# A change to a kernel

A Trainium2 kernel in Tile. Each change is traced through the code before it is run; then its result is given, and at the end why.

## The inputs

From the reference program:

~~~python
D_MODEL = 1024
BATCH = 1
SEQ = 1024
DEPTH = 2
DEC_BATCH = 1
DEC_SEQ = 64
PAST_LEN = 512
CHUNK = 64
N_MIXERS = 2
N_CONV_LAYERS = (DEPTH + 1) // 2
N_MLA_LAYERS = DEPTH // 2
CONV_WIDTH = 3
CONV_DIM = D_MODEL
N_HEADS = 16
QK_NOPE_DIM = 64
QK_ROPE_DIM = 32
V_HEAD_DIM = 64
QK_DIM = QK_NOPE_DIM + QK_ROPE_DIM
Q_LORA_RANK = 256
KV_LORA_RANK = 128
MLA_GATE_DIM = N_HEADS * V_HEAD_DIM
MLA_IN_DIM = Q_LORA_RANK + KV_LORA_RANK + QK_ROPE_DIM + MLA_GATE_DIM
ROPE_THETA = 10000.0
Q_BLOCK = 128
EPS = 1e-6
SM_SCALE = QK_DIM ** -0.5
NEG_INF = -1e30
kernel_name = "hybrid_shortconv_mla_stream_step"
_drawn_inputs = setup_inputs
def setup_inputs(seed: int = 0) -> dict:
    key = jax.random.key(seed)
    ks = jax.random.split(key, 20)
    f32 = jnp.float32
    def nrm(k, shape, scale):
        return jax.random.normal(k, shape, f32) * scale
    return {
        "x_prompt": nrm(ks[0], (BATCH, SEQ, D_MODEL), 1.0),
        "x_sample": nrm(ks[1], (DEC_BATCH, DEC_SEQ, D_MODEL), 1.0),
        "state_conv": nrm(ks[2], (N_CONV_LAYERS, DEC_BATCH, CONV_WIDTH - 1, CONV_DIM), 1.0),
        "cache_ckv": nrm(ks[3], (N_MLA_LAYERS, DEC_BATCH, PAST_LEN, KV_LORA_RANK), 1.0),
        "cache_krope": nrm(ks[4], (N_MLA_LAYERS, DEC_BATCH, PAST_LEN, QK_ROPE_DIM), 1.0),
        "norm_g": 1.0 + nrm(ks[5], (DEPTH, D_MODEL), 0.05),
        "final_norm_g": 1.0 + nrm(ks[6], (D_MODEL,), 0.05),
        "conv_w_in": nrm(ks[7], (N_CONV_LAYERS, D_MODEL, 4 * CONV_DIM), D_MODEL ** -0.5),
        "conv_w": nrm(ks[8], (N_CONV_LAYERS, CONV_WIDTH, CONV_DIM), CONV_WIDTH ** -0.5),
        "conv_w_out": nrm(ks[9], (N_CONV_LAYERS, CONV_DIM, D_MODEL), CONV_DIM ** -0.5),
        "mla_w_in": nrm(ks[10], (N_MLA_LAYERS, D_MODEL, MLA_IN_DIM), D_MODEL ** -0.5),
        "mla_q_norm_g": 1.0 + nrm(ks[11], (N_MLA_LAYERS, Q_LORA_RANK), 0.05),
        "mla_w_qb": nrm(ks[12], (N_MLA_LAYERS, Q_LORA_RANK, N_HEADS * QK_DIM), Q_LORA_RANK ** -0.5),
        "mla_kv_norm_g": 1.0 + nrm(ks[13], (N_MLA_LAYERS, KV_LORA_RANK), 0.05),
        "mla_w_kvb": nrm(ks[14], (N_MLA_LAYERS, KV_LORA_RANK, N_HEADS * (QK_NOPE_DIM + V_HEAD_DIM)), KV_LORA_RANK ** -0.5),
        "mla_w_out": nrm(ks[15], (N_MLA_LAYERS, MLA_GATE_DIM, D_MODEL), MLA_GATE_DIM ** -0.5),
    }
def setup_inputs(seed=0):
    import zlib
    import numpy as np
    out = dict(_drawn_inputs(seed))
    spreads = {}
    factors = {'cache_krope': 3.106, 'mla_q_norm_g': 8.0}
    for name, (base, spread) in spreads.items():
        noise = np.random.default_rng([zlib.crc32(name.encode()), seed]).standard_normal(out[name].shape)
        drawn = base * np.exp(spread * noise) if base else spread * noise
        out[name] = __import__('jax').numpy.asarray(drawn.astype(out[name].dtype))
    for name, factor in factors.items():
        out[name] = (out[name] * factor).astype(out[name].dtype)
    return out
~~~

## The kernel

This version passes the check below.

~~~python
from contextlib import ExitStack
import numpy as np
import concourse.bass as bass
import concourse.tile as tile
from concourse import mybir
from concourse.masks import make_identity
from concourse._compat import with_exitstack
F32 = mybir.dt.float32
F32R = mybir.dt.float32r
I32 = mybir.dt.int32
AF = mybir.ActivationFunctionType
ALU = mybir.AluOpType
AX = mybir.AxisListType
PSUM = bass.MemoryType.PSUM
D = 1024
SEQ = 1024
DEC = 64
PAST = 512
T = SEQ + DEC
P = 128
KD = D // P
H = 16
NOPE, ROPE, VD = 64, 32, 64
QKD = NOPE + ROPE
QL, KVL = 256, 128
EPS = 1e-6
SM_SCALE = QKD ** -0.5
KEYS_S = PAST + DEC
CH = 64
NQT = SEQ // P
MASK_ROWS = SEQ // P
C_ST, C_CW, C_NG, C_FG, C_QG, C_KG = 0, 16, 40, 56, 64, 66
N_SMALL = 67
def r32(ap):
    return ap.bitcast(F32)
@with_exitstack
def kernel_body(ctx, tc, xT, small, w1, w2, w3, w3r, wpair, wqr, wv, wkT, w4,
                       cacheT, cacheN, kropeT, cosT, sinT, qmask, kmask,
                       o_y, o_conv, o_ckv, o_kr):
    nc = tc.nc
    V, A, G, PE, SP = nc.vector, nc.scalar, nc.gpsimd, nc.tensor, nc.sync
    x1_d = nc.dram_tensor("x1_scratch", (KD, P, T), F32, kind="Internal").ap()
    qr_d = nc.dram_tensor("qr_scratch", (2, H, ROPE, T), F32, kind="Internal").ap()
    const = ctx.enter_context(tc.tile_pool(name="const", bufs=1))
    pool_ps = [tc.alloc_tile_pool(name="ps_a", bufs=1, space=PSUM)]
    wp = [tc.alloc_tile_pool(name="wpool", bufs=1, side="right")]
    cnt = [0]
    def nm(s):
        cnt[0] += 1
        return f"{s}_{cnt[0]}"
    banks = {"g": 8}
    def gps(tag="g"):
        return pool_ps[0].tile([P, 512], F32, tag=tag, name=nm(tag), bufs=banks[tag])
    def sps():
        return pool_ps[0].tile([P, 1024], F32, tag="s", name=nm("s"), bufs=banks["s"])
    def new_psum(name, **tags):
        pool_ps[0].release()
        pool_ps[0] = tc.alloc_tile_pool(name=name, bufs=1, space=PSUM, reuse_waits="tile")
        banks.clear()
        banks.update(tags)
    sm = const.tile([P, N_SMALL + 2], F32, name="sm")
    SP.dma_start(out=sm[:, :N_SMALL], in_=small)
    ident = const.tile([P, P], F32, name="ident")
    make_identity(nc, ident)
    ones = const.tile([P, P], F32, name="ones")
    V.memset(ones, 1.0)
    gq = sm[:, N_SMALL:N_SMALL + 2]
    V.tensor_scalar_mul(gq, sm[:, C_QG:C_QG + 2], SM_SCALE)
    WN = [1024]
    def load_w(src, n, view=None, into=None, lo_engine=None):
        raw = wp[0].tile([P, WN[0]], F32, tag="wraw", name=nm("wraw"), bufs=3)
        if into is None:
            hi = wp[0].tile([P, WN[0]], F32R, tag="whi", name=nm("whi"), bufs=2)
            lo = wp[0].tile([P, WN[0]], F32R, tag="wlo", name=nm("wlo"), bufs=2)
        else:
            hi, lo = into
        dst = raw[:, :n] if view is None else view(raw[:, :n])
        SP.dma_start(out=dst, in_=src)
        A.copy(out=hi[:, :n], in_=raw[:, :n])
        (lo_engine or G).tensor_sub(lo[:, :n], raw[:, :n], r32(hi[:, :n]))
        return hi, lo
    def mm(ps, lhsT, rhs, start, stop):
        PE.matmul(ps, lhsT, rhs, start=start, stop=stop)
    def gemm(ps, wh, wl, xh, xl, nk):
        for k in range(nk):
            mm(ps, wh(k), xh(k), k == 0, False)
            mm(ps, wh(k), xl(k), False, False)
            mm(ps, wl(k), xh(k), False, k == nk - 1)
    def rstd(accs, out, n, width, tag="g"):
        offs = list(range(0, width - P, P)) + [width - P]
        nb = len(offs)
        p_ = gps(tag)
        for j, o in enumerate(offs):
            for i, acc in enumerate(accs):
                mm(p_[:, j:j + 1], acc[:, o:o + P], ones[:, 0:1], i == 0, i == len(accs) - 1)
        v, y, t = (const.tile([P, 9], F32, tag=k, name=nm(k), bufs=1)[:, :nb] for k in ("rsv", "rsy", "rst"))
        V.tensor_scalar(v, p_[:, :nb], 1.0 / n, EPS, op0=ALU.mult, op1=ALU.add)
        V.tensor_scalar(t.bitcast(I32), v.bitcast(I32), 1, None, op0=ALU.logical_shift_right)
        V.tensor_scalar(y.bitcast(I32), t.bitcast(I32), -1.0, float(0x5F3759DF), op0=ALU.mult, op1=ALU.add)
        for _ in range(3):
            V.tensor_mul(t, y, y)
            V.scalar_tensor_tensor(t, t, -0.5, v, op0=ALU.mult, op1=ALU.mult)
            V.scalar_tensor_tensor(y, t, 1.5, y, op0=ALU.add, op1=ALU.mult)
        return lambda: spread(y, offs, out, width, tag)
    def spread(y, offs, out, width, tag):
        nb = len(offs)
        for j0 in range(0, nb, 4):
            p_ = gps(tag)
            b0 = offs[j0]
            for j in range(j0, min(j0 + 4, nb)):
                dg = const.tile([P, P], F32, tag="dg", name=nm("dg"), bufs=2)
                V.tensor_scalar_mul(dg, ident, y[:, j:j + 1])
                o = offs[j] - b0
                mm(p_[:, o:o + P], ones, dg, True, True)
            b1 = min(b0 + 512, width)
            A.copy(out=out[:, b0:b1], in_=p_[:, :b1 - b0])
    CHK = [(0, 384), (384, 768), (768, T)]
    pX = tc.alloc_tile_pool(name="pX", bufs=1, side="right")
    XH = pX.tile([P, KD, T], F32R, name="XH")
    XL = pX.tile([P, KD, T], F32R, name="XL")
    p1 = tc.alloc_tile_pool(name="p1", bufs=1)
    YH = p1.tile([P, KD, T], F32R, name="YH")
    YL = p1.tile([P, KD, T], F32R, name="YL")
    rb = p1.tile([P, T], F32, name="rb")
    rb2 = p1.tile([P, T], F32, name="rb2")
    nconv = p1.tile([P, KD, 4], F32, name="nconv")
    def load_x(c):
        c0, c1 = CHK[c]
        n = c1 - c0
        for k in range(KD):
            s = p1.tile([P, 384], F32, tag="xst", name=nm("xst"), bufs=4)
            SP.dma_start(out=s[:, :n], in_=xT[k][:, c0:c1])
            g = sm[:, C_NG + k:C_NG + k + 1]
            A.activation(out=XH[:, k, c0:c1], in_=s[:, :n], func=AF.Copy, scale=g)
            V.scalar_tensor_tensor(XL[:, k, c0:c1], s[:, :n], g, r32(XH[:, k, c0:c1]), op0=ALU.mult, op1=ALU.subtract)
            if k == 0:
                A.activation(out=rb[:, c0:c1], in_=s[:, :n], func=AF.Square)
            else:
                q = p1.tile([P, 384], F32, tag="tA", name=nm("sq"), bufs=2)
                A.activation(out=q[:, :n], in_=s[:, :n], func=AF.Square)
                V.tensor_add(rb[:, c0:c1], rb[:, c0:c1], q[:, :n])
    def finish_x(c):
        c0, c1 = CHK[c]
        end = rstd([rb[:, c0:c1]], rb[:, c0:c1], D, c1 - c0)
        def rest():
            end()
            V.tensor_mul(rb2[:, c0:c1], rb[:, c0:c1], rb[:, c0:c1])
        return rest
    def conv_mm(c, W):
        c0, c1 = CHK[c]
        n = c1 - c0
        wh, wl = W
        ps_ = gps()
        gemm(ps_[:, :n],
             lambda k: wh[:, k * P:(k + 1) * P], lambda k: wl[:, k * P:(k + 1) * P],
             lambda k: XH[:, k, c0:c1], lambda k: XL[:, k, c0:c1], KD)
        return ps_
    def conv_evac(ct, u, zt, part, c, ps_):
        c0, c1 = CHK[c]
        n = c1 - c0
        segs = [(c0, c1)] if c1 <= SEQ else [(c0, SEQ), (SEQ, T)]
        if part == 1:
            for s0, s1 in segs:
                o = 2 if s1 <= SEQ else 4
                V.tensor_mul(u[:, s0 + o:s1 + o], ps_[:, s0 - c0:s1 - c0], rb2[:, s0:s1])
        elif part == 2:
            for s0, s1 in segs:
                o = 2 if s1 <= SEQ else 4
                V.tensor_mul(u[:, s0 + o:s1 + o], ps_[:, s0 - c0:s1 - c0], u[:, s0 + o:s1 + o])
            if c == 2:
                V.tensor_copy(nconv[:, ct, 0:2], u[:, SEQ:SEQ + 2])
                V.tensor_copy(nconv[:, ct, 2:4], u[:, T + 2:T + 4])
        elif part == 3:
            z = p1.tile([P, 384], F32, tag="tZ", name=nm("z"), bufs=3)
            zt[c] = z
            V.tensor_mul(z[:, :n], ps_[:, :n], rb[:, c0:c1])
            A.activation(out=z[:, :n], in_=z[:, :n], func=AF.Silu)
            G.tensor_mul(z[:, :n], z[:, :n], rb[:, c0:c1])
        else:
            z = zt[c]
            cv = p1.tile([P, 384], F32, tag="tC", name=nm("cv"), bufs=2)
            V.tensor_mul(z[:, :n], ps_[:, :n], z[:, :n])
            cw = [sm[:, C_CW + j * 8 + ct:C_CW + j * 8 + ct + 1] for j in range(3)]
            for s0, s1 in segs:
                o = 0 if s1 <= SEQ else 2
                a0, a1 = s0 - c0, s1 - c0
                A.activation(out=cv[:, a0:a1], in_=u[:, s0 + o:s1 + o], func=AF.Copy, scale=cw[0])
                for j in (1, 2):
                    V.scalar_tensor_tensor(cv[:, a0:a1], u[:, s0 + o + j:s1 + o + j], cw[j], cv[:, a0:a1], op0=ALU.mult, op1=ALU.add)
            V.tensor_mul(cv[:, :n], cv[:, :n], z[:, :n])
            A.copy(out=YH[:, ct, c0:c1], in_=cv[:, :n])
            G.tensor_sub(YL[:, ct, c0:c1], cv[:, :n], r32(YH[:, ct, c0:c1]))
    PARTS = [1, 2, 3, 0]
    for ct in range(KD):
        u = p1.tile([P, SEQ + DEC + 4], F32, tag="u", name=nm("u"), bufs=2)
        V.memset(u[:, 0:2], 0.0)
        V.tensor_copy(u[:, SEQ + 2:SEQ + 4], sm[:, C_ST:C_ST + 16].rearrange("p (r t) -> p t r", r=2)[:, ct, :])
        zt = {}
        if ct == 0:
            W = {}
            for c in range(3):
                for pi, part in enumerate(PARTS):
                    if c == 0:
                        into = None if pi < 2 else (YH[:, 4 + pi, :1024], YL[:, 4 + pi, :1024])
                        W[part] = load_w(w1[ct][part], 1024, into=into)
                    if pi == 0:
                        load_x(c)
                        held = []
                    held.append((part, conv_mm(c, W[part])))
                    if pi == 0:
                        end = finish_x(c)
                    if pi == 2:
                        end()
                        for part_, ps_ in held:
                            conv_evac(ct, u, zt, part_, c, ps_)
                    if pi == 3:
                        conv_evac(ct, u, zt, part, c, held[-1][1])
        else:
            for part in PARTS:
                W = load_w(w1[ct][part], 1024)
                for c in range(3):
                    conv_evac(ct, u, zt, part, c, conv_mm(c, W))
    SP.dma_start(out=o_conv, in_=nconv.rearrange("p a b -> p (a b)"))
    acc1 = const.tile([P, T], F32, name="acc1")
    for dt in range(KD):
        wh, wl = load_w(w2[dt], 1024)
        xr = p1.tile([P, T + 4], F32, tag="u", name=nm("xr"), bufs=2)
        SP.dma_start(out=xr[:, :T], in_=xT[dt])
        g = sm[:, C_NG + 8 + dt:C_NG + 9 + dt]
        for c, (c0, c1) in enumerate(CHK):
            n = c1 - c0
            ps = gps()
            gemm(ps[:, :n],
                 lambda k: wh[:, k * P:(k + 1) * P], lambda k: wl[:, k * P:(k + 1) * P],
                 lambda k: YH[:, k, c0:c1], lambda k: YL[:, k, c0:c1], KD)
            V.tensor_add(xr[:, c0:c1], ps[:, :n], xr[:, c0:c1])
            A.activation(out=XH[:, dt, c0:c1], in_=xr[:, c0:c1], func=AF.Copy, scale=g)
            V.scalar_tensor_tensor(XL[:, dt, c0:c1], xr[:, c0:c1], g, r32(XH[:, dt, c0:c1]), op0=ALU.mult, op1=ALU.subtract)
            if dt == 0:
                A.activation(out=acc1[:, c0:c1], in_=xr[:, c0:c1], func=AF.Square)
            else:
                q = p1.tile([P, 384], F32, tag="tA", name=nm("sq"), bufs=2)
                A.activation(out=q[:, :n], in_=xr[:, c0:c1], func=AF.Square)
                V.tensor_add(acc1[:, c0:c1], acc1[:, c0:c1], q[:, :n])
        SP.dma_start(out=x1_d[dt], in_=xr[:, :T])
    p1.release()
    new_psum("ps_b", z=2, g=2, s=2)
    ZQ, ZS = 1, (1, 1, 2, 1, 1, 1)
    pz = tc.alloc_tile_pool(name="pz", bufs=1, reuse_waits="tile")
    SZ = pz.tile([P, KD, T], F32, name="SZ")
    pq = tc.alloc_tile_pool(name="pq", bufs=1, reuse_waits="tile")
    QNH = pq.tile([P, 2, SEQ], F32R, name="QNH")
    QNL = pq.tile([P, 2, SEQ], F32R, name="QNL")
    CKH = pq.tile([P, SEQ], F32R, name="CKH")
    CKL = pq.tile([P, SEQ], F32R, name="CKL")
    KR = pq.tile([P, SEQ], F32R, name="KR")
    KR64 = slice(64, 96)
    p3 = tc.alloc_tile_pool(name="p3", bufs=1, reuse_waits="tile")
    QNS = p3.tile([P, 2, 2, DEC], F32R, name="QNS")
    CSH = p3.tile([P, KEYS_S], F32R, name="CSH")
    CSL = p3.tile([P, KEYS_S], F32R, name="CSL")
    CNH = p3.tile([P, 5, P], F32R, name="CNH")
    CNL = p3.tile([P, 5, P], F32R, name="CNL")
    KSR = p3.tile([96, KEYS_S], F32R, name="KSR")
    QSR = p3.tile([96, H, DEC], F32R, name="QSR")
    p3t = tc.alloc_tile_pool(name="p3t", bufs=1, reuse_waits="tile")
    cosb, sinb = SZ[:, 6, :], SZ[:, 7, :]
    ql = [SZ[:, 2, :], SZ[:, 3, :], SZ[:, 4, :]]
    kr = SZ[0:ROPE, 5, :]
    kall = SZ[ROPE:2 * ROPE, 5, :KEYS_S]
    SP.dma_start(out=cosb, in_=cosT)
    SP.dma_start(out=sinb, in_=sinT)
    SHUF = [(i + 16) % 32 for i in range(32)]
    r1 = acc1
    def xg(ps, wh, wl, c0, c1):
        gemm(ps, lambda k: wh[:, k * P:(k + 1) * P], lambda k: wl[:, k * P:(k + 1) * P],
             lambda k: XH[:, k, c0:c1], lambda k: XL[:, k, c0:c1], KD)
    def split(hi, lo, src):
        A.copy(out=hi, in_=src)
        V.tensor_sub(lo, src, r32(hi))
    def z_stream():
        W = {0: load_w(w3[3], 1024)}
        for f in range(KD):
            wh, wl = W.pop(f)
            for c, (c0, c1) in enumerate(CHK):
                ps = gps("z")[:, :c1 - c0]
                for k in range(KD):
                    ws = slice(k * P, (k + 1) * P)
                    mm(ps, wh[:, ws], XH[:, k, c0:c1], k == 0, False)
                    mm(ps, wh[:, ws], XL[:, k, c0:c1], False, False)
                    mm(ps, wl[:, ws], XH[:, k, c0:c1], False, k == KD - 1)
                    if k == KD // 2 - 1:
                        yield
                if c == 0 and f + 1 < KD:
                    W[f + 1] = load_w(w3[4 + f], 1024)
                V.tensor_mul(SZ[:, f, c0:c1], ps, r1[:, c0:c1])
                yield
    zs = z_stream()
    def Z(n):
        for _ in range(n):
            next(zs, None)
    end = rstd([acc1], r1, D, T)
    lat = {}
    def latent_mm(f, c):
        c0, c1 = CHK[c]
        if c == 0:
            lat[f] = load_w(w3[f], 1024)
        ps = gps("z")[:, :c1 - c0]
        xg(ps, *lat[f], c0, c1)
        return ps
    def latent_evac(f, c, ps):
        c0, c1 = CHK[c]
        V.tensor_mul(ql[f][:, c0:c1], ps, r1[:, c0:c1])
    held = [latent_mm(0, 0), latent_mm(0, 1)]
    end()
    for c in range(2):
        latent_evac(0, c, held[c])
    latent_evac(0, 2, latent_mm(0, 2))
    for c in range(3):
        latent_evac(1, c, latent_mm(1, c))
    aq = SZ[:, 5, :]
    bq = p3t.tile([P, T], F32, name="bq")
    A.activation(out=aq, in_=ql[0], func=AF.Square)
    A.activation(out=bq, in_=ql[1], func=AF.Square)
    latent_evac(2, 0, latent_mm(2, 0))
    end = rstd([aq, bq], aq, QL, T)
    for c in (1, 2):
        latent_evac(2, c, latent_mm(2, c))
    end()
    for f in range(2):
        V.scalar_tensor_tensor(ql[f], ql[f], gq[:, f:f + 1], aq, op0=ALU.mult, op1=ALU.mult)
        split(QNS[:, f, 0, :], QNS[:, f, 1, :], ql[f][:, SEQ:])
    A.activation(out=bq, in_=ql[2], func=AF.Square)
    wr = wp[0].tile([P, 1024], F32, tag="wraw", name="wr_raw", bufs=3)
    SP.dma_start(out=wr[:, :KD * ROPE], in_=w3r)
    wrs = wp[0].tile([P, 1024], F32R, tag="whi", name="wrs", bufs=2)
    wr3 = wr[:, :KD * ROPE].rearrange("p (k f) -> p k f", f=ROPE)
    wrs3 = wrs[:, :KD * 2 * ROPE].rearrange("p (k f) -> p k f", f=2 * ROPE)
    split(wrs3[:, :, 0:ROPE], wrs3[:, :, ROPE:2 * ROPE], wr3)
    for c, (c0, c1) in enumerate(CHK):
        n = c1 - c0
        ps = gps("z")
        for k in range(KD):
            mm(ps[:2 * ROPE, :n], wrs3[:, k, :], XH[:, k, c0:c1], k == 0, False)
            mm(ps[:2 * ROPE, :n], wrs3[:, k, :], XL[:, k, c0:c1], False, k == KD - 1)
        t1 = p3t.tile([P, 512], F32, tag="qt1", name=nm("kt1"), bufs=2)[:ROPE]
        t2 = p3t.tile([P, 512], F32, tag="qt2", name=nm("kt2"), bufs=2)[:ROPE]
        A.copy(out=t1[:, :n], in_=ps[ROPE:2 * ROPE, :n])
        V.tensor_add(t1[:, :n], ps[:ROPE, :n], t1[:, :n])
        V.tensor_mul(t1[:, :n], t1[:, :n], r1[:ROPE, c0:c1])
        V.stream_shuffle(t2[:, :n], t1[:, :n], SHUF)
        V.tensor_mul(t2[:, :n], t2[:, :n], sinb[:ROPE, c0:c1])
        V.tensor_mul(t1[:, :n], t1[:, :n], cosb[:ROPE, c0:c1])
        V.tensor_add(kr[:, c0:c1], t1[:, :n], t2[:, :n])
        if c == 0:
            for f in range(2):
                split(QNH[:, f, :], QNL[:, f, :], ql[f][:, :SEQ])
    end = rstd([bq], bq, KVL, T)
    SP.dma_start(out=o_kr, in_=kr)
    split(KR[0:32, :], KR[32:64, :], kr[:, :SEQ])
    def q_rope(g, c):
        c0, c1 = [(0, 512), (512, 1024), (1024, T)][c]
        n = c1 - c0
        if c != 1:
            raw = wp[0].tile([P, 1024], F32, tag="wraw", name=nm("wraw"), bufs=3)
            wh = p3t.tile([P, 256], F32R, tag="wqh", name=nm("wqh"), bufs=2)
            wl = p3t.tile([P, 256], F32R, tag="wql", name=nm("wql"), bufs=2)
            SP.dma_start(out=raw[:, :256], in_=wqr[:, g * 256:(g + 1) * 256])
            split(wh, wl, raw[:, :256])
            lat["q"] = wh, wl
        wh, wl = lat["q"]
        ps = gps()
        if c < 2:
            xh, xl = (lambda k: QNH[:, k, c0:c1]), (lambda k: QNL[:, k, c0:c1])
        else:
            xh, xl = (lambda k: QNS[:, k, 0, :]), (lambda k: QNS[:, k, 1, :])
        gemm(ps[:, :n], lambda k: wh[:, k * P:(k + 1) * P], lambda k: wl[:, k * P:(k + 1) * P], xh, xl, 2)
        t1 = p3t.tile([P, 512], F32, tag="qt1", name=nm("qt1"), bufs=2)
        t2 = p3t.tile([P, 512], F32, tag="qt2", name=nm("qt2"), bufs=2)
        V.stream_shuffle(t2[:, :n], ps[:, :n], SHUF)
        V.tensor_mul(t1[:, :n], ps[:, :n], cosb[:, c0:c1])
        G.tensor_mul(t2[:, :n], t2[:, :n], sinb[:, c0:c1])
        V.tensor_add(t1[:, :n], t1[:, :n], t2[:, :n])
        qh = p3t.tile([P, 512], F32R, tag="qrh", name=nm("qrh"), bufs=2)
        qlo = p3t.tile([P, 512], F32R, tag="qrl", name=nm("qrl"), bufs=1)
        A.copy(out=qh[:, :n], in_=t1[:, :n])
        G.tensor_sub(qlo[:, :n], t1[:, :n], r32(qh[:, :n]))
        for s, t in ((0, qh), (1, qlo)):
            SP.dma_start(out=qr_d[s, 4 * g:4 * g + 4, :, c0:c1].rearrange("h r t -> (h r) t"), in_=r32(t[:, :n]))
    for g in range(4):
        q_rope(g, 2)
        Z(1)
    for s, rows in ((0, slice(0, 32)), (1, slice(32, 64)), (0, slice(64, 96))):
        SP.dma_start(out=r32(QSR[rows]), in_=qr_d[s, :, :, SEQ:].rearrange("h r t -> r h t"))
    end()
    V.scalar_tensor_tensor(ql[2], ql[2], sm[:, C_KG:C_KG + 1], bq, op0=ALU.mult, op1=ALU.mult)
    split(CKH, CKL, ql[2][:, :SEQ])
    SP.dma_start(out=o_ckv, in_=ql[2])
    SP.dma_start(out=kall[:, :PAST], in_=kropeT)
    V.tensor_copy(kall[:, PAST:], kr[:, SEQ:])
    A.copy(out=KSR[0:32, :], in_=kall)
    A.copy(out=KSR[32:64, :], in_=kall)
    V.tensor_sub(KSR[64:96, :], kall, r32(KSR[32:64, :]))
    craw = wp[0].tile([P, 1024], F32, tag="wraw", name="craw", bufs=3)
    SP.dma_start(out=craw[:, :PAST], in_=cacheT)
    SP.dma_start(out=craw[:, PAST:], in_=cacheN)
    A.copy(out=CSH[:, :PAST], in_=craw[:, :PAST])
    G.tensor_sub(CSL[:, :PAST], craw[:, :PAST], r32(CSH[:, :PAST]))
    cn3 = craw[:, PAST:].rearrange("p (j f) -> p j f", f=P)
    A.copy(out=CNH[:, 0:4, :], in_=cn3)
    G.tensor_sub(CNL[:, 0:4, :], cn3, r32(CNH[:, 0:4, :]))
    split(CSH[:, PAST:], CSL[:, PAST:], ql[2][:, SEQ:])
    for g in range(4):
        for c in range(2):
            q_rope(g, c)
            Z(ZQ)
    ps = gps()
    PE.transpose(out=ps[:DEC, :P], in_=ql[2][:, SEQ:], identity=ident)
    split(CNH[:DEC, 4, :], CNL[:DEC, 4, :], ps[:DEC, :P])
    p3t.release()
    pS = tc.alloc_tile_pool(name="pS", bufs=1, reuse_waits="tile")
    def softmax(S3, n, Pt, rows=P):
        st = const.tile([P, 4], F32, tag="st", name=nm("st"), bufs=4)
        V.tensor_reduce(out=st[:, 0:1], in_=S3, axis=AX.XY, op=ALU.max, negate=True)
        A.activation(out=Pt, in_=S3, func=AF.Exp, bias=st[:, 0:1], accum_out=st[:, 1:2])
        V.reciprocal(st[:, 2:3], st[:, 1:2])
        G.tensor_scalar(Pt, Pt, st[:, 2:3], 1.0, op0=ALU.mult, op1=ALU.mult)
    PSH = pS.tile([P, 5, 2 * P], F32R, name="PSH")
    PSL = pS.tile([P, 5, 2 * P], F32R, name="PSL")
    os_ = const.tile([P, 8, DEC], F32, name="os_")
    def add_halves(out, ps3):
        A.copy(out=out, in_=ps3[:, :, 1, :])
        V.tensor_add(out, ps3[:, :, 0, :], out)
    def sample_q(half):
        wh, wl = load_w(wpair[4 * half:4 * half + 4, :, 0:256].rearrange("h p f -> p h f"), 1024,
                        lambda t: t.rearrange("p (h f) -> p h f", f=256))
        ps = gps()
        for j in range(4):
            for k in range(2):
                rhs = QNS[:, k].rearrange("p a t -> p (a t)")
                o = j * 256 + k * P
                mm(ps[:, j * P:(j + 1) * P], wh[:, o:o + P], rhs, k == 0, False)
                mm(ps[:, j * P:(j + 1) * P], wl[:, o:o + P], rhs, False, k == 1)
        t = pS.tile([P, 4, DEC], F32, tag="qt", name=nm("qst"))
        add_halves(t, ps.rearrange("p (j a t) -> p j a t", a=2, t=DEC))
        QS = pS.tile([P, 4, 2, DEC], F32R, tag="QS", name=nm("QS"))
        split(QS[:, :, 0, :], QS[:, :, 1, :], t)
        return QS
    def sample_quarter(qd, QS):
        raw = wp[0].tile([P, 1024], F32, tag="wraw", name=nm("wraw"), bufs=3)
        wsh = pS.tile([P, 2, 256], F32R, tag="wsh", name=nm("wsh"))
        wsl = pS.tile([P, 2, 256], F32R, tag="wsl", name=nm("wsl"))
        raw = raw[:, :512].rearrange("p (a f) -> p a f", a=2)
        for a, src in enumerate((wkT, wv)):
            SP.dma_start(out=raw[:, a, :], in_=src[:, qd * 256:(qd + 1) * 256])
        A.copy(out=wsh, in_=raw)
        G.tensor_sub(wsl, raw, r32(wsh))
        wkh, wkl, wvh, wvl = wsh[:, 0, :], wsl[:, 0, :], wsh[:, 1, :], wsl[:, 1, :]
        Z(ZS[0])
        pp = [gps(), gps()]
        for j in range(4):
            h = 4 * qd + j
            pr, rows = (h // 2) % 4, slice(64 * (h % 2), 64 * (h % 2) + 64)
            rhs = QS[rows, pr].rearrange("p a t -> p (a t)")
            o = pp[h % 2][:, (j // 2) * P:(j // 2 + 1) * P]
            mm(o, wkh[rows, (pr % 2) * P:(pr % 2 + 1) * P], rhs, True, False)
            mm(o, wkl[rows, (pr % 2) * P:(pr % 2 + 1) * P], rhs, False, True)
        t = pS.tile([P, 4, DEC], F32, tag="qt", name=nm("qat"))
        t2 = t.rearrange("p (j r) t -> p r j t", r=2)
        for r in range(2):
            add_halves(t2[:, r], pp[r][:, :256].rearrange("p (j a t) -> p j a t", a=2, t=DEC))
        QAH = pS.tile([P, 4, DEC], F32R, tag="qh", name=nm("QAH"))
        QAL = pS.tile([P, 4, DEC], F32R, tag="ql", name=nm("QAL"))
        split(QAH, QAL, t)
        Z(ZS[1])
        nk = KEYS_S // 2
        Pts = []
        for g in range(2):
            S = sps()
            qah = QAH[:, 2 * g:2 * g + 2, :].rearrange("p h t -> p (h t)")
            qal = QAL[:, 2 * g:2 * g + 2, :].rearrange("p h t -> p (h t)")
            qr = QSR[:, 4 * qd + 2 * g:4 * qd + 2 * g + 2, :].rearrange("p h t -> p (h t)")
            for b in range(2):
                o = S[:, b * 512:b * 512 + nk]
                ks = slice(b * nk, (b + 1) * nk)
                mm(o, qah, CSH[:, ks], True, False)
                mm(o, qah, CSL[:, ks], False, False)
                mm(o, qal, CSH[:, ks], False, False)
                mm(o, qr, KSR[:, ks], False, True)
            Pt = pS.tile([P, KEYS_S], F32, tag="Ps", name=nm("Ps"), bufs=2)
            softmax(S.rearrange("p (b n) -> p b n", b=2)[:, :, :nk], nk, Pt)
            Pts.append(Pt)
        Z(ZS[2])
        for g in range(2):
            Pt = Pts[g]
            tp = gps()
            for j in range(4):
                PE.transpose(out=tp[:, j * P:(j + 1) * P], in_=Pt[:, j * P:(j + 1) * P], identity=ident)
            split(PSH[:, 0:4, g * P:(g + 1) * P], PSL[:, 0:4, g * P:(g + 1) * P], tp.rearrange("p (j q) -> p j q", q=P))
            tp = gps()
            PE.transpose(out=tp[:DEC, :P], in_=Pt[:, PAST:], identity=ident)
            split(PSH[:DEC, 4, g * P:(g + 1) * P], PSL[:DEC, 4, g * P:(g + 1) * P], tp[:DEC, :P])
            Z(ZS[3 + g])
        ps = gps()
        for j in range(5):
            r = slice(0, P if j < 4 else DEC)
            mm(ps[:, :256], CNH[r, j, :], PSH[r, j, :], j == 0, False)
            mm(ps[:, :256], CNH[r, j, :], PSL[r, j, :], False, False)
            mm(ps[:, :256], CNL[r, j, :], PSH[r, j, :], False, j == 4)
        OLH = pS.tile([P, 2 * P], F32R, tag="qh", name=nm("OLH"))
        OLL = pS.tile([P, 2 * P], F32R, tag="ql", name=nm("OLL"))
        split(OLH, OLL, ps[:, :256])
        Z(ZS[5])
        ps = gps()
        for j in range(2):
            o = ps[:, j * P:(j + 1) * P]
            mm(o, wvh[:, j * P:(j + 1) * P], OLH[:, j * P:(j + 1) * P], True, False)
            mm(o, wvh[:, j * P:(j + 1) * P], OLL[:, j * P:(j + 1) * P], False, False)
            mm(o, wvl[:, j * P:(j + 1) * P], OLH[:, j * P:(j + 1) * P], False, True)
        p4 = ps[:, :256].rearrange("p (j a t) -> p j a t", a=2, t=DEC)
        for a in range(2):
            rows = slice(64 * a, 64 * a + 64)
            A.copy(out=os_[rows, 2 * qd:2 * qd + 2, :], in_=p4[rows, :, a, :])
    for qd in range(4):
        if qd % 2 == 0:
            QS = sample_q(qd // 2)
        sample_quarter(qd, QS)
    pS.release()
    p3.release()
    NQ = 3
    QB, KB = {}, {}
    pk = tc.alloc_tile_pool(name="pk", bufs=1, reuse_waits="tile")
    for i in (0, 1):
        KB[i] = pk.tile([P, 2, SEQ], F32R, name=f"KB{i}")
        QB[i] = pk.tile([P, 2, SEQ], F32R, name=f"QB{i}")
    MR = slice(96, 96 + MASK_ROWS)
    def fixed_rows(i):
        mst = pk.tile([P, 2, 512], F32R, tag="stg", name=nm("mst"), bufs=2)
        m2 = r32(mst).rearrange("p a b -> p (a b)")
        SP.dma_start(out=m2[0:MASK_ROWS], in_=qmask)
        SP.dma_start(out=m2[32:32 + MASK_ROWS], in_=kmask)
        V.tensor_copy(QB[i][MR, 0, :], m2[0:MASK_ROWS])
        V.tensor_copy(KB[i][MR, 0, :], m2[32:32 + MASK_ROWS])
        V.tensor_copy(KB[i][KR64, 0, :], r32(KR[0:32, :]))
        V.tensor_copy(KB[i][KR64, 1, :], r32(KR[32:64, :]))
    for i in (0, 1):
        fixed_rows(i)
    def gen_qk(hp):
        wh, wl = load_w(wpair[hp], 384)
        for j in range(2):
            h = 2 * hp + j
            for s in range(2):
                SP.dma_start(out=r32(QB[h % NQ][KR64, s, :]), in_=qr_d[s, h, :, :SEQ])
        def step(kind, c):
            cs = slice(c * 512, (c + 1) * 512)
            ps = gps()
            if kind == "k":
                gemm(ps, lambda k: wh[:, 256:384], lambda k: wl[:, 256:384],
                     lambda k: CKH[:, cs], lambda k: CKL[:, cs], 1)
            else:
                gemm(ps, lambda k: wh[:, k * P:(k + 1) * P], lambda k: wl[:, k * P:(k + 1) * P],
                     lambda k: QNH[:, k, cs], lambda k: QNL[:, k, cs], 2)
            stg = pk.tile([P, 2, 512], F32R, tag="stg", name=nm("stg"), bufs=2)
            split(stg[:, 0, :], stg[:, 1, :], ps)
            for j in range(2):
                dst = (KB if kind == "k" else QB)[(2 * hp + j) % NQ]
                SP.dma_start(out=r32(dst[0:64, :, cs]), in_=r32(stg[64 * j:64 * j + 64]))
        return [lambda kind=kind, c=c: step(kind, c) for c in range(2) for kind in "kq"]
    for f in gen_qk(0):
        f()
        Z(2)
    Z(99)
    for f in range(KD):
        A.activation(out=SZ[:, f, :], in_=SZ[:, f, :], func=AF.Silu)
        G.tensor_mul(SZ[:, f, SEQ:], SZ[:, f, SEQ:], os_[:, f, :])
    new_psum("ps_c", g=4, s=2)
    pX.release()
    wp[0].release()
    WN[0] = 384
    wp[0] = tc.alloc_tile_pool(name="wpool2", bufs=1, side="right", reuse_waits="tile")
    pk2 = tc.alloc_tile_pool(name="pk2", bufs=1, side="right", reuse_waits="tile")
    KB[2] = pk2.tile([P, 2, SEQ], F32R, name="KB2")
    QB[2] = pk2.tile([P, 2, SEQ], F32R, name="QB2")
    fixed_rows(2)
    pa = tc.alloc_tile_pool(name="pa", bufs=1, reuse_waits="tile")
    def gen_v(qd):
        VB = [pa.tile([P, NQT, 2, P], F32R, tag="VB", name=nm("VB"), bufs=3) for _ in range(2)]
        wh, wl = load_w(wv[:, qd * 256:(qd + 1) * 256], 256)
        def step(j2):
            ps = gps()
            for jj in range(2):
                j = 2 * j2 + jj
                o = ps[:, jj * 256:(jj + 1) * 256]
                ks = slice(j * P, (j + 1) * P)
                mm(o, CKH[:, ks], wh[:, :256], True, False)
                mm(o, CKH[:, ks], wl[:, :256], False, False)
                mm(o, CKL[:, ks], wh[:, :256], False, True)
            src = ps.rearrange("p (j h v) -> p j h v", j=2, v=VD)
            for a in range(2):
                vb = VB[a][:, 2 * j2:2 * j2 + 2]
                split(vb[:, :, :, 0:VD], vb[:, :, :, VD:P], src[:, :, 2 * a:2 * a + 2, :])
        return VB, [lambda j2=j2: step(j2) for j2 in range(NQT // 2)]
    VBS = {}
    def front(h, i):
        qb, kb = QB[h % NQ], KB[h % NQ]
        n = P * (i + 1)
        if n <= 512:
            nb, w, S = 1, n, gps()
        else:
            nb, w, S = 2, n // 2, sps()
        qs = slice(i * P, (i + 1) * P)
        for b in range(nb):
            o = S[:, b * 512:b * 512 + w]
            ks = slice(b * w, (b + 1) * w)
            mm(o, qb[0:104, 0, qs], kb[0:104, 0, ks], True, False)
            mm(o, qb[0:96, 0, qs], kb[0:96, 1, ks], False, False)
            mm(o, qb[0:96, 1, qs], kb[0:96, 0, ks], False, True)
        if nb == 1:
            Pt = pa.tile([P, 512], F32, tag="Ph", name=nm("Ph"), bufs=2)
            S3 = S[:, None, :w]
        else:
            Pt = pa.tile([P, SEQ], F32, tag="Pt", name=nm("Pt"), bufs=2)
            S3 = S.rearrange("p (b n) -> p b n", b=2)[:, :, :w]
        softmax(S3, w, Pt[:, :n])
        return Pt
    PP = {}
    def back(h, i, Pt):
        pr, sub = i // 2, i % 2
        if (h, pr) not in PP:
            big = pr in (1, 3)
            PP[h, pr] = [pa.tile([P, 8 if big else 6, 256], F32R, tag=f"{x}{int(big)}", name=nm(x), bufs=1) for x in ("PH", "PL")]
            last = False
        else:
            last = True
        PH, PL = PP[h, pr]
        for j0 in range(0, i + 1, 4):
            m = min(4, i + 1 - j0)
            tp = gps()
            for j in range(m):
                PE.transpose(out=tp[:, j * P:(j + 1) * P], in_=Pt[:, (j0 + j) * P:(j0 + j + 1) * P], identity=ident)
            split(PH[:, j0:j0 + m, sub * P:(sub + 1) * P], PL[:, j0:j0 + m, sub * P:(sub + 1) * P],
                  tp[:, :m * P].rearrange("p (j q) -> p j q", q=P))
        return (lambda: pv(h, pr)) if last else None
    def pv(h, pr):
        PH, PL = PP[h, pr]
        nj = 2 * pr + 2
        hp = h // 2
        vb = VBS[h // 4][hp % 2]
        ps = gps()
        for j in range(nj):
            c0 = P if j == nj - 1 else 0
            lhsT = vb[:, j, h % 2, :]
            mm(ps[:, c0:256], lhsT, PH[:, j, c0:], j == 0, False)
            mm(ps[:, c0:256], lhsT, PL[:, j, c0:], False, j == nj - 1)
        ot = pa.tile([P, 256], F32, tag="ot", name=nm("ot"), bufs=2)
        ol = pa.tile([P, 256], F32, tag="ol", name=nm("ol"), bufs=2)
        rows = slice(64 * (h % 2), 64 * (h % 2) + 64)
        A.copy(out=ol[0:64], in_=ps[64:128, :256])
        V.tensor_add(ot[rows], ps[0:64, :256], ol[0:64])
        cs = slice(pr * 256, (pr + 1) * 256)
        G.tensor_mul(SZ[rows, hp, cs], SZ[rows, hp, cs], ot[rows])
    ORDER = [6, 0, 7, 1, 2, 4, 3, 5]
    SKEW, PVD = 2, 1
    steps = [(h, i) for h in range(H) for i in ORDER]
    VBS[0], todo = gen_v(0)
    pend, late = [], []
    for n, (h, i) in enumerate(steps):
        if n % 8 == 0:
            if h % 2 and h + 1 < H:
                todo += gen_qk((h + 1) // 2)
            if h % 4 == 2 and h + 2 < H:
                VBS[h // 4 + 1], st = gen_v(h // 4 + 1)
                todo += st
        pend.append((h, i, front(h, i)))
        if len(pend) > SKEW:
            late.append(back(*pend.pop(0)))
            if len(late) > PVD:
                f = late.pop(0)
                if f:
                    f()
        if todo:
            todo.pop(0)()
    for p_ in pend:
        late.append(back(*p_))
    for f in late:
        if f:
            f()
    pa.release()
    pk.release()
    pq.release()
    pk2.release()
    wp[0].release()
    new_psum("ps_d", g=8)
    WN[0] = 1024
    wp[0] = tc.alloc_tile_pool(name="wpool3", bufs=1, side="right", reuse_waits="tile")
    pr_ = tc.alloc_tile_pool(name="po_r", bufs=1, side="right", reuse_waits="tile")
    po = tc.alloc_tile_pool(name="po", bufs=1, reuse_waits="tile")
    GRP = [[(0, 416), (416, 832)], [(832, T)]]
    OS = {}
    for grp in GRP:
        for c0, c1 in grp:
            for k in range(KD):
                pool = pr_ if c0 == 0 else po
                oh = pool.tile([P, c1 - c0], F32R, name=f"OH{c0}_{k}")
                ol = pool.tile([P, c1 - c0], F32R, name=f"OL{c0}_{k}")
                split(oh, ol, SZ[:, k, c0:c1])
                OS[c0, k] = oh, ol
    X2 = po.tile([P, KD, 832], F32, name="X2")
    fins = []
    def finish(x2, c0, c1, a0, sq):
        n = c1 - c0
        rf = po.tile([P, 416], F32, tag="rf", name=nm("rf"), bufs=2)
        end = rstd([acc1[:, c0:c1], sq], rf[:, :n], D, n)
        yield
        yield
        end()
        for dt in range(KD):
            (G if dt % 3 == 2 and c1 == T else V).tensor_mul(x2[:, dt, a0:a0 + n], x2[:, dt, a0:a0 + n], rf[:, :n])
            (A if dt % 2 and c1 == T else SP).dma_start(out=o_y[dt][:, c0:c1], in_=x2[:, dt, a0:a0 + n])
            if dt == 3:
                yield
    def advance():
        if fins and next(fins[0], 0) == 0:
            fins.pop(0)
    for gi, grp in enumerate(GRP):
        b0, b1 = grp[0][0], grp[-1][1]
        x2 = X2 if gi == 0 else po.tile([P, KD, 256], F32, name="X2b")
        for dt in range(KD):
            wh, wl = load_w(w4[dt], 1024, lo_engine=V if gi and dt % 2 else G)
            x1 = po.tile([P, 832], F32, tag="x1", name=nm("x1"), bufs=2)
            SP.dma_start(out=x1[:, :b1 - b0], in_=x1_d[dt][:, b0:b1])
            for c0, c1 in grp:
                n = c1 - c0
                a0, a1 = c0 - b0, c1 - b0
                ps = gps()
                gemm(ps[:, :n],
                     lambda k: wh[:, k * P:(k + 1) * P], lambda k: wl[:, k * P:(k + 1) * P],
                     lambda k: OS[c0, k][0], lambda k: OS[c0, k][1], KD)
                xs = x2[:, dt, a0:a1]
                V.tensor_add(xs, ps[:, :n], x1[:, a0:a1])
                if dt == 0:
                    A.activation(out=acc1[:, c0:c1], in_=xs, func=AF.Square)
                else:
                    q = po.tile([P, 416], F32, tag="sq", name=nm("sq"), bufs=3)
                    A.activation(out=q[:, :n], in_=xs, func=AF.Square)
                    if dt < KD - 1:
                        V.tensor_add(acc1[:, c0:c1], acc1[:, c0:c1], q[:, :n])
                    else:
                        fins.append(finish(x2, c0, c1, a0, q[:, :n]))
                A.activation(out=xs, in_=xs, func=AF.Copy, scale=sm[:, C_FG + dt:C_FG + dt + 1])
            advance()
    while fins:
        advance()
    po.release()
    pr_.release()
    wp[0].release()
    pz.release()
    pool_ps[0].release()
_OUTS = [((KD, P, T), "float32"), ((P, KD * 4), "float32"), ((P, T), "float32"), ((ROPE, T), "float32")]
def _tiles(w, nf):
    k, f = w.shape
    return np.ascontiguousarray(w.reshape(k // P, P, f // nf, nf).transpose(2, 1, 0, 3)).reshape(f // nf, P, (k // P) * nf)
def _constants():
    inv = (1.0 / (10000.0 ** (np.arange(0, ROPE, 2, dtype=np.float32) / np.float32(ROPE)))).astype(np.float32)
    pos = np.concatenate([np.arange(SEQ), PAST + np.arange(DEC)]).astype(np.float32)
    ang = pos[:, None] * inv[None, :]
    cos, sin = np.cos(ang).astype(np.float32).T, np.sin(ang).astype(np.float32).T
    cosT = np.tile(np.concatenate([cos, cos], 0), (4, 1))
    sinT = np.tile(np.concatenate([-sin, sin], 0), (4, 1))
    chunk = np.arange(SEQ) // CH
    rows = np.arange(MASK_ROWS)[:, None]
    qmask = np.where(chunk[None, :] == 2 * rows, -1e30, 0.0).astype(np.float32)
    kmask = np.where(chunk[None, :] == 2 * rows + 1, 1.0, 0.0).astype(np.float32)
    return np.ascontiguousarray(cosT), np.ascontiguousarray(sinT), qmask, kmask
def kernel(**inputs):
    import concourse.bacc as _bacc
    from concourse.bass_utils import run_bass_kernel_spmd as _run
    a = {k: np.asarray(v) for k, v in inputs.items()}
    x = np.concatenate([a["x_prompt"][0], a["x_sample"][0]], axis=0)
    xT = np.ascontiguousarray(x.T).reshape(KD, P, T)
    small = np.concatenate([
        a["state_conv"][0, 0].reshape(16, P),
        a["conv_w"][0].reshape(24, P),
        a["norm_g"].reshape(16, P),
        a["final_norm_g"].reshape(8, P),
        a["mla_q_norm_g"].reshape(2, P),
        a["mla_kv_norm_g"].reshape(1, P),
    ], axis=0)
    small = np.ascontiguousarray(small.T)
    w1 = _tiles(a["conv_w_in"][0], P).reshape(4, 8, P, 1024).transpose(1, 0, 2, 3)
    w2 = _tiles(a["conv_w_out"][0], P)
    wi = a["mla_w_in"][0]
    w3 = _tiles(np.concatenate([wi[:, :QL + KVL], wi[:, QL + KVL + ROPE:]], axis=1), P)
    w3r = _tiles(wi[:, QL + KVL:QL + KVL + ROPE], ROPE)[0]
    wqb = a["mla_w_qb"][0].reshape(2, P, H, QKD)
    wkvb = a["mla_w_kvb"][0].reshape(P, H, NOPE + VD)
    wqn = wqb[..., :NOPE].reshape(2, P, 8, P).transpose(2, 1, 0, 3).reshape(8, P, 256)
    wk = wkvb[..., :NOPE].reshape(P, 8, P).transpose(1, 0, 2)
    wpair = np.concatenate([wqn, wk], axis=2)
    wqr = wqb[..., NOPE:].reshape(2, P, 4, P).transpose(1, 2, 0, 3).reshape(P, 1024)
    wv = wkvb[..., NOPE:].reshape(P, 1024)
    wkT = wkvb[..., :NOPE].reshape(P, 8, P).transpose(2, 1, 0).reshape(P, 1024)
    w4 = _tiles(a["mla_w_out"][0], P)
    ck = a["cache_ckv"][0, 0]
    cacheT = ck.T
    cacheN = ck.reshape(4, P, P).transpose(1, 0, 2).reshape(P, PAST)
    kropeT = a["cache_krope"][0, 0].T
    cosT, sinT, qmask, kmask = _constants()
    ins = dict(xT=xT, small=small, w1=w1, w2=w2, w3=w3, w3r=w3r, wpair=wpair, wqr=wqr, wv=wv, wkT=wkT, w4=w4,
               cacheT=cacheT, cacheN=cacheN, kropeT=kropeT, cosT=cosT, sinT=sinT, qmask=qmask, kmask=kmask)
    nc = _bacc.Bacc("TRN2", target_bir_lowering=False, num_devices=1)
    arrays, args = {}, []
    for name, v in ins.items():
        v = np.ascontiguousarray(v)
        arrays[f"in_{name}"] = v
        args.append(nc.dram_tensor(f"in_{name}", v.shape, mybir.dt.from_np(v.dtype), kind="ExternalInput").ap())
    for i, (shape, dtype) in enumerate(_OUTS):
        args.append(nc.dram_tensor(f"out_{i}", shape, mybir.dt.from_np(np.dtype(dtype)), kind="ExternalOutput").ap())
    with tile.TileContext(nc) as tc:
        kernel_body(tc, *args)
    r = _run(nc, [arrays], core_ids=[0])
    y, cv, ckv, kr = (np.asarray(r.results[0][f"out_{i}"]) for i in range(4))
    y = y.reshape(D, T).T
    cv = cv.reshape(P, KD, 2, 2).transpose(2, 3, 1, 0).reshape(2, 2, D)
    ckv, kr = ckv.T, kr.T
    c = np.ascontiguousarray
    return (
        c(y[:SEQ])[None], c(y[SEQ:])[None],
        c(cv[0])[None, None], c(ckv[:SEQ])[None, None], c(kr[:SEQ])[None, None],
        c(cv[1])[None, None], c(ckv[SEQ:])[None, None], c(kr[SEQ:])[None, None],
    )
~~~

## The check

Each version is built for the chip and then run in the instruction-level simulator with its race detector on. The run must end, and the outputs must be finite and agree with the reference within bounds. A version can fail by a data race, a semaphore race, a deadlock, NaN or inf, wrong values, a read of memory that it has not written, or a refusal by the build. The simulator fills memory that was never written with NaN and refuses most reads of bytes that still belong to an earlier tile. Tile gives a tile its slot at its first write; tiles of one tag take their slots in the order in which the code first writes them, while other ready work may be reordered; a deadlock over slots is found when the kernel is built. The race detector takes semaphore waits and drains, with what follows from them, as order. Queue order serves between TensorE's matmuls and transposes, except in the row-tile case below; on another engine it does not order a compute instruction's write after an earlier compute instruction's read, whatever the distance. It also counts as data races, when nothing orders them, two engines on one PSUM bank and 32-partition quadrant, reads included; two matmuls from different row tiles of one tiling mode into one bank and quadrant; and two Pool instructions in which different Q7 cores both read or both write the same 16 partitions, the cores being counted from each operand's start partition. A wait on an engine's compute instruction covers its earlier compute instructions. Most reads of SBUF or PSUM bytes last written under another tensor's name are refused, padding included.

## Change 1, to the kernel above

~~~diff
--- before.py
+++ after.py
@@ -659,8 +659,8 @@
         V.tensor_add(ot[rows], ps[0:64, :256], ol[0:64])
         cs = slice(pr * 256, (pr + 1) * 256)
         G.tensor_mul(SZ[rows, hp, cs], SZ[rows, hp, cs], ot[rows])
-    ORDER = [6, 0, 7, 1, 2, 4, 3, 5]
-    SKEW, PVD = 2, 1
+    ORDER = [0, 6, 1, 7, 4, 2, 5, 3]
+    SKEW, PVD = 2, 2
     steps = [(h, i) for h in range(H) for i in ORDER]
     VBS[0], todo = gen_v(0)
     pend, late = [], []
~~~

### Trace

1. The diff has one hunk with two edits.
   - `ORDER` changes from [6,0,7,1,2,4,3,5] to [0,6,1,7,4,2,5,3]. This alters the sequence of `front`/`back` calls and the use of tags `PH0`/`PL0`, `PH1`/`PL1`, `Ph`, `Pt`, `g` and `s`.
   - `PVD` changes from 1 to 2, so each `pv` runs one trip later. That prolongs the life of the PH/PL tiles and of the `VB` tiles. Shapes and operands are unchanged.

2. Coverage: does the new order still visit each i once? It is a permutation of 0..7. Pairs i//2 run 0,3,0,3,2,1,2,1, so each pair opens and closes within a head. In each pair the even i still precedes the odd one (0,1; 6,7; 4,5; 2,3). `pv` reads `PH[:, j, c0:]` with c0=P only at j = nj-1, the part that only the odd i writes. No unwritten read results.

3. Timing per trip n: `front` of step n, then `back` of step n-2, then the `late` pop, then one `todo`. With `len(late) > PVD` and PVD=2, the pv of the pair closed by step m comes at trip m+4; before it was m+3.

4. PH slots: `bufs=1`, with `big = pr in (1, 3)`. Pair 0 closes at index 2, and its pv follows `back` of index 4 in code, which opens pair 2 on the same tags PH0/PL0. Likewise pair 3 closes at index 3, with pv after `back` of index 5, which opens pair 1 on PH1/PL1. Each opener's `split` therefore waits on a pv written after it. In the old order, the pv always preceded the next opener of that tag.

5. Is that inversion fatal by itself? The split needs the pv's matmuls. These need the older PH data, `vb`, and a `g` slot for `ps = gps()`. The opener holds at most two `tp` tiles of the four in `new_psum("ps_c", g=4, s=2)`. Other ready work may be reordered, so with two slots left the pv can run first. The inversion alone closes, provided no other `g` tile is held.

6. What else holds `g` tiles? `gen_v` steps: `ps = gps()`, then splits into VB[0] and VB[1], tag `VB` with `bufs=3`. At head 2, `h % 4 == 2` calls `gen_v(1)`. Heads 0 and 1 use the first VB tile, heads 2 and 3 the second. The new VB[0] takes the third slot; the new VB[1] needs the first tile's release, hence every pv of head 1. `todo` is otherwise empty: head 1's four `gen_qk` steps went in trips 0 to 3. So step 0 of gen_v runs at trip (2,0).

7. Head 1's last pvs: pair 2 closes at (1, index 6), pv at trip (2,2); pair 1 closes at (1, index 7), pv at trip (2,3). Walking tag `g` in code order:
   - (2,0): S for i=0 and two tp for i=5 drain; gen_v step 0 takes G0, held because its split into the new VB[1] lacks a slot.
   - (2,1): front i=6 uses tag `s`; one tp for i=3 drains; step 1 takes G1, held.
   - (2,2): S for i=1 drains; back of i=0 opens pair 0, one tp waiting on pv(1,2); that pv takes the fourth slot, its matmuls run, both drain. Step 2 takes G2, held.
   - (2,3): front i=7 uses `s`; back of i=6 opens pair 3 on PH1, with two tp tiles (m=4, m=3), and then pv(1,1) asks for `ps`.

8. At (2,3) the slots hold G0, G1, G2 and the first tp. G0 to G2 wait for the VB slot, so for pv(1,1). The first tp waits for PH1, which pair 1 of head 1 holds until pv(1,1). The second tp and pv's `ps` have no slot. Can `ps` overtake? First writes of one tag keep code order, so the second tp and then `ps` come after all four holders. The cycle is closed.

9. Does the same count wrongly condemn the old code? There the final pv of head 1 is at (2,2), before the third gen_v step. Only G0 and G1 are held, and back of (2, index 0) opens PH1, whose pv(1,1) ran at (2,1). Its two tp tiles drain, and the pv gets a slot. The old code passes this point, agreeing with its known result.

10. Remaining places: `Ph` and `Pt` each keep two slots, and their tiles drain through transposes independent of this cycle until (2,3). No engine operand changes, and SBUF sizes are equal.

11. Weighing: the slot cycle at head 2 follows on every schedule, from the in-order `g` first writes, and is met at build before any data is compared. The forecast is a deadlock over PSUM `g`, `VB` and `PH1` slots.

Verdict before the run: it deadlocks (chance of passing: 5 in 100).

### Result

The version deadlocked.

~~~text
DeadlockException: Deadlock detected!
Tile whi_1025_7644 (needed by I-7647, InstTensorCopy from kernel.py::79) is waiting for a slot of tag 'whi' of pool 'wpool2' (bufs=2); all of that tag's slots are held by whi_839_6834, whi_902_7120.
Tile wraw_1279_8743 (needed by I-8746, InstDMACopy from kernel.py::78) is waiting for a slot of tag 'wraw' of pool 'wpool2' (bufs=3); all of that tag's slots are held by wraw_1024_7643, wraw_1093_7933, wraw_1156_8219.
Tile VB_837_6832 (needed by I-6870, InstTensorCopy from kernel.py::279) is waiting for a slot of tag 'VB' of pool 'pa' (bufs=3); all of that tag's slots are held by VB_713_6306, VB_714_6307, VB_836_6831.
Tile Pt_874_7008 (needed by I-7011, InstActivation from kernel.py::425) is waiting for a slot of tag 'Pt' of pool 'pa' (bufs=2); all of that tag's slots are held by Pt_848_6879, Pt_863_6955.
Tile g_868_6970 (needed by I-6971, InstMatmult from kernel.py::640) is waiting for a slot of tag 'g' of pool 'ps_c' (bufs=4); all of that tag's slots are held by g_846_6861, g_851_6892, g_861_6937, g_867_6963.
Tile PH_865_6961 (needed by I-6968, InstTensorCopy from kernel.py::279) is waiting for a slot of tag 'PH1' of pool 'pa' (bufs=1); all of that tag's slots are held by PH_830_6801.
Tile s_911_7160 (needed by I-7161, InstMatmult from kernel.py::83) is waiting for a slot of tag 's' of pool 'ps_c' (bufs=2); all of that tag's slots are held by s_873_7001, s_882_7043.
If the tiles on a line above must be live at the same time, raise bufs= for their tag or give some of them another tag.
  line 819, in kernel: with tile.TileContext(nc) as tc:
~~~

## Trying a fix

Steps 7 and 8 found it: g_846, g_851 and g_861 are gen_v evacuations awaiting VB_837; g_867 awaits PH_865, and g_868 has no slot. PH_830 and the old VB wait for pv(1,1). A repair must start gen_v after that pv.

~~~diff
--- before.py
+++ after.py
@@ -669,7 +669,7 @@
             if h % 2 and h + 1 < H:
                 todo += gen_qk((h + 1) // 2)
-            if h % 4 == 2 and h + 2 < H:
-                VBS[h // 4 + 1], st = gen_v(h // 4 + 1)
-                todo += st
+        if n % 8 == 4 and h % 4 == 2 and h + 2 < H:
+            VBS[h // 4 + 1], st = gen_v(h // 4 + 1)
+            todo += st
         pend.append((h, i, front(h, i)))
         if len(pend) > SKEW:
~~~

The previous head's last pv comes at trip 3, so gen_v steps at trips 4 to 7 find their VB slot free behind earlier code. Each opener then holds at most two tp tiles before its pv, within four g slots. todo empties before the next gen_qk, and head 4 reads VB later. Order and PVD stay; no space is added. The remaining PH inversions and the scheduler's handling of them are the risk, which looks small. Chance of passing: 88 in 100.

The patched version passed the check.

The run confirms that starting `gen_v` four trips later in heads 2, 6 and 10 clears every deadlock the build met, with the new `ORDER` and `PVD = 2` kept; the patched version was not run on a chip. It cures the fault and gives up four trips of lead before head 4, 8 or 12. "A repair must start gen_v after that pv" is too strong: an earlier pv would also break the cycle.

## Why change 1 failed

The rule that decides the case, that first writes of one tag keep code order, comes from the check's description. Before the change, each pv stood in the code ahead of the next opener of its `PH` tag, and the last pv of head 1 ahead of the third `gen_v` step, so a `g` slot was left for it.

On a chip. The build stops while the instructions are being ordered, so no program exists and nothing reaches a chip.

The trace in hindsight. The forecast was right. Steps 6 to 8 decided it, and they hold. Step 9's count of the old order also holds: its pv(1,1) falls at (2,1) and its last pv of head 1 at (2,2), before the third `gen_v` step. The result settles step 5's proviso: other `g` tiles were indeed held. The patched version fits that reading: with `gen_v` moved past (2,3), step 4's inversions remain and the build closes.

To carry over. When a change delays a consumer in a software pipeline, list in code order the first writes of each shared tag around it, and check that the tiles ahead of the consumer's own that only it can release leave it a slot of that tag, counting side work such as `gen_v` whose tiles wait for the same consumer.
